# A change to a kernel

A Trainium2 kernel in Tile. Each change is traced through the code before it is run; then its result is given, and at the end why.

## The inputs

From the reference program:

~~~python
D_MODEL = 1024
BATCH = 1
SEQ = 128
DEPTH = 2
DEC_BATCH = 1
DEC_SEQ = 1024
PAST_LEN = 128
GRID_W = 64
D_FF = 4 * D_MODEL
EPS = 1e-6
D_RNN = D_MODEL // 2
RNN_BLOCKS = 8
RNN_BLOCK = D_RNN // RNN_BLOCKS
CONV_W = 4
LRU_C = 8.0
D_POOL = D_MODEL // 2
POOL_WINDOWS = (2, 4, 8, 16)
POOL_GROUP = D_POOL // len(POOL_WINDOWS)
N_HEADS = 16
QK_NOPE = 64
QK_ROPE = 32
V_HEAD = 64
Q_RANK = 384
KV_RANK = 256
ROPE_BASE = 10000.0
Q_BLOCK = 128
kernel_name = "hybrid_rglru_pool_mla_dit_step"
~~~

The reference program's inputs, by name, type and shape:

~~~text
x_prompt: float32 [1, 128, 1024]
x_sample: float32 [1, 1024, 1024]
state_l0_lru: float32 [1, 2, 512]
cache_l1_ckv: float32 [1, 128, 256]
cache_l1_kpe: float32 [1, 128, 32]
c: float32 [1, 1024]
c_ctx: float32 [1024]
l0_w_mod: float32 [1024, 6144]
l0_b_mod: float32 [6144]
l0_g_mix: float32 [1024]
l0_g_ffn: float32 [1024]
l0_w_in: float32 [1024, 1536]
l0_conv_w: float32 [4, 512]
l0_conv_b: float32 [512]
l0_lru_w_a: float32 [2, 8, 64, 64]
l0_lru_b_a: float32 [2, 512]
l0_lru_w_i: float32 [2, 8, 64, 64]
l0_lru_b_i: float32 [2, 512]
l0_lru_lam: float32 [2, 512]
l0_pool_w: float32 [4, 128, 128]
l0_pool_scale: float32 [512]
l0_w_out: float32 [1024, 1024]
l0_ffn_w1: float32 [1024, 4096]
l0_ffn_w2: float32 [4096, 1024]
l1_w_mod: float32 [1024, 6144]
l1_b_mod: float32 [6144]
l1_g_mix: float32 [1024]
l1_g_ffn: float32 [1024]
l1_w_in: float32 [1024, 672]
l1_g_q: float32 [384]
l1_w_qb: float32 [384, 1536]
l1_g_kv: float32 [256]
l1_w_kvb: float32 [256, 2048]
l1_w_out: float32 [1024, 1024]
l1_ffn_w1: float32 [1024, 4096]
l1_ffn_w2: float32 [4096, 1024]
g_final: float32 [1024]
~~~

## The kernel

This version passes the check below. Parts that the changes do not touch are left out, as marked.

~~~python
import numpy as np
import concourse.bass as bass
import concourse.tile as tile
from concourse import mybir
from concourse.masks import make_identity
F32 = mybir.dt.float32
F32R = mybir.dt.float32r
AF = mybir.ActivationFunctionType
OP = mybir.AluOpType
AX = mybir.AxisListType
PSUM = bass.MemoryType.PSUM
DRAM = bass.MemoryType.DRAM
_E = mybir.EngineType
MANUAL = {_E.PE, _E.DVE}
P = 128
D = 1024
KT = D // P
NS = 1024
NP = 128
T = NS + NP
CH = 384
NC = T // CH
SPLIT = NS - 2 * CH
Q = 288
NQ = T // Q
QS = NS - (NQ - 1) * Q
GAP = 8
TL = T + GAP
POFF = NS + GAP
LCH = [(0, 384), (384, 384), (768, 392)]
PADW = TL + 16
NK = T + NP
DFF = 4096
EPS = 1e-6
HEADS = 16
QR = 384
KVR = 256
SCALE = 96.0 ** -0.5
WINDOWS = (2, 4, 8, 16)
V_BMOD = [0, 48]
V_GMIX = [96, 112]
V_GFFN = [104, 120]
V_GFIN = 128
V_CW = 136
V_CB = 152
V_BA = 156
V_BI = 164
V_LAM = 172
V_PS = 180
V_H0 = 184
V_GQ = 192
V_GKV = 195
V_N = 200
LATE = (("A11", 0), ("A12", 1), ("S3", 5), ("A22", 4), ("S2", 3), ("S1", 6), ("S4", 2))
PLAIN = (14, 15)
SLOW = {5} | {5 + 15 * r // 2 + d for r in range(16) for d in (5, 7)}
SB, TB, GB, OB = 3, 3, 1, 1
ORDER = {"pe": "Q0 Q1 Q2 T0 T1 T2 P F", "act": "Y X H0 H1 E0 E1 E2 H2", "ve": "Y X M0 M1 M2 B L0 L1 L2"}
def body(tc, A, O):
    with tc.manual_schedule(engines={mybir.EngineType.PE}):
        emit(tc, A, O)
def emit(tc, A, O):
    nc = tc.nc
    act = nc.scalar.activation
    ve = nc.vector
    po = nc.gpsimd
    mm = nc.tensor.matmul
    def pool(name, bufs=1, side="left", space=None):
        kw = dict(name=name, bufs=bufs, reuse_waits="tile")
        if space is not None:
            kw["space"] = space
        if space != DRAM:
            kw["side"] = side
        else:
            kw.pop("reuse_waits")
        return tc.tile_pool(**kw)
    class Scope:
        def __init__(self, *a, **k):
            self.cm = pool(*a, **k)
            self.p = self.cm.__enter__()
            self.n = a[0]
            self.i = 0
        def t(self, shape, dt=F32, tag=None, bufs=None):
            self.i += 1
            nm = f"{self.n}_{tag or 't'}_{self.i}"
            kw = dict(name=nm)
            kw["tag"] = tag or nm
            if bufs is not None:
                kw["bufs"] = bufs
            return self.p.tile(list(shape), dt, **kw)
        def close(self):
            self.cm.__exit__(None, None, None)
    class Each:
        def __init__(self, name, side="left"):
            self.name, self.side, self.all = name, side, []
        def t(self, shape, dt=F32, tag=None, bufs=None):
            self.all.append(Scope(f"{self.name}{len(self.all)}", side=self.side))
            return self.all[-1].t(shape, dt, tag, bufs)
        def close(self):
            while self.all:
                self.all.pop().close()
# ... lines 102 to 107 left out
    def bank():
        return state["ps"].t([P, 512], tag="b", bufs=8)
    cond = cs.t([P, KT, 2])
    nc.sync.dma_start(cond, A["cond"])
# ... lines 112 to 126 left out
    sc_ffn = [cs.t([P, KT, 2]) for _ in range(2)]
    def split(hi, lo, src, eng=ve):
        if eng is None:
            po.tensor_scalar(hi, src, 1.0, 0.0, op0=OP.mult, op1=OP.add)
            eng = po
        else:
            act(hi, src, AF.Copy)
        eng.tensor_tensor(lo, src, hi.bitcast(F32), op=OP.subtract)
    def mm3(out, wh, wl, hh, hl, start, stop):
        mm(out, wh, hh, start=start, stop=False)
        mm(out, wh, hl, start=False, stop=False)
        mm(out, wl, hh, start=False, stop=stop)
    def load(src, cols=1024, scope=None, bufs=8):
        raw = (scope or wp).t([P, 1024], tag="at" if scope and bufs == 3 else "raw", bufs=bufs if scope else 3)
        nc.sync.dma_start(raw[:, :cols], src)
        return raw[:, :cols]
    def parts(raw, scope=None, tag="hl", bufs=3, eng=ve):
        s = scope or state["wl"]
        cols = raw.shape[-1]
        h = s.t([P, cols], F32R, tag=tag + "h", bufs=bufs)
        l = s.t([P, cols], F32R, tag=tag + "l", bufs=bufs)
        split(h, l, raw, eng=eng)
        return h, l
    def unit(src, cols=1024, scope=None, tag="hl", bufs=3, eng=ve):
        return parts(load(src, cols), scope, tag, bufs, eng)
    def mod_scale(l, which):
        o, g0, f0 = ((sc_mix, V_GMIX, 8), (sc_ffn, V_GFFN, 32))[which]
        g = vec[:, g0[l]:g0[l] + KT].unsqueeze(2).to_broadcast([P, KT, 2])
        ve.scalar_tensor_tensor(o[l], mod[l][:, f0:f0 + KT, :], 1.0, g, op0=OP.add, op1=OP.mult)
    def mod_steps(l, r, scope=None, bufs=8):
        pm = bank()
        ve.memset(pm, 0.0)
        for k in range(KT):
            raw = load(A[f"w_mod{l}"][k * P:(k + 1) * P, r * 1024:(r + 1) * 1024], scope=scope, bufs=bufs)
            for hf in range(2):
                g = 32 * (2 * (k % 2) + hf)
                mm(pm[g:g + 2, :], sil[:, k, :], raw[:, hf * 512:(hf + 1) * 512],
                   start=k < 2, stop=k >= KT - 2, tile_position=(0, g))
            yield
        row = (scope or wp).t([P, 512], tag="at" if scope and bufs == 3 else "raw", bufs=bufs if scope else 3)
        act(row, pm, AF.Copy)
        tp = bank()
# ... lines 169 to 178 left out
    def mod_slow(l, r, s, rs):
        acc = [s.t([P, CH], tag="acc", bufs=2) for _ in range(2)]
        for k in range(KT):
            if k % 3 == 0:
                raws = rs.t([P, 2, 2, Q], F32R, tag="at", bufs=3).rearrange("p a b q -> p (a b q)").bitcast(F32)
            raw = raws[:, k % 3 * CH:(k % 3 + 1) * CH]
            nc.sync.dma_start(raw, A[f"w_mod{l}"][k * P:(k + 1) * P, r * CH:(r + 1) * CH])
            for q in range(2):
                if k == 0:
                    ve.tensor_scalar(acc[q], raw, sil[:, k, q:q + 1], None, op0=OP.mult)
                else:
                    ve.scalar_tensor_tensor(acc[q], raw, sil[:, k, q:q + 1], acc[q], op0=OP.mult, op1=OP.add)
        pm = bank()
        ve.memset(pm, 0.0)
# ... lines 193 to 205 left out
    def run(*gens):
        for g in gens:
            for _ in g:
                pass
    def groups(c, ch=Q):
        cut = NS - c * ch
        return [(0, ch, 0)] if cut >= ch else [(0, cut, 0), (cut, ch, 1)]
    class Norm:
        def __init__(self, n, scope, ch=Q):
            self.n, self.s, self.ch = n, scope, ch
            self.acc, self.rs = {}, {}
        def square(self, c, x, eng=po, acc=None):
            if c not in self.acc:
                self.acc[c] = self.s.t([P, self.ch], tag="acc", bufs=2) if acc is None else acc
                act(self.acc[c], x, AF.Square)
            else:
                q = self.s.t([P, self.ch], tag="sq", bufs=2)
                act(q, x, AF.Square)
                eng.tensor_tensor(self.acc[c], self.acc[c], q, op=OP.add)
# ... lines 225 to 261 left out
    def tick(us):
        for g in list(ahead):
            g[1] -= us
            if g[1] <= 0:
                g[1] = next(g[0], None)
                if g[1] is None:
                    ahead.remove(g)
    def begin(g):
        ahead.append([g, next(g)])
    class Tail:
        def __init__(self, norm, x, apply=None, eng=lambda c, m: po, wait=(2.5,) * NQ):
            self.norm, self.x, self.apply, self.due, self.eng, self.wait = norm, x, apply, [], eng, wait
        def after(self, c, m):
            self.norm.square(c, self.x[c][:, m, :], self.eng(c, m))
            if m == KT - 1:
                begin(self.norm.stat(c, self.ready, wait=self.wait[c]))
        def ready(self, c):
            if self.apply:
                self.apply(c)
            else:
                self.due.append(c)
    def accum(x, b, m, c, gate, gap=0):
        for a, e, g in groups(c):
            o = gap if g else 0
            xv = x[c][:, m, a:e]
            done = ve.scalar_tensor_tensor(xv, b[:, a + o:e + o], gate[:, m, g:g + 1], xv, op0=OP.mult, op1=OP.add)
        return done.ins if hasattr(done, "ins") else done
    def project(u, hs, c):
        b = bank()
        wh, wl = u
        hh, hl = hs[c]
        n = hh.shape[-1]
        for k in range(KT):
            mm3(b[:, :n], wh[:, k * P:(k + 1) * P], wl[:, k * P:(k + 1) * P], hh[:, k, :], hl[:, k, :],
                k == 0, k == KT - 1)
        tick(n / 99)
        return b
    def chunk_pairs(s, n, ch=Q):
        return [(s.t([P, KT, ch], F32R), s.t([P, KT, ch], F32R)) for _ in range(n)]
    ht = Scope("ht")
    hs = chunk_pairs(ht, NC, CH)
# ... lines 303 to 307 left out
    def first_norm(c):
        for k in range(KT):
            nm.square(c, xin[c][:, k, :], eng=ve)
        yield from nm.stat(c)
        for k in range(KT):
            xv = xin[c][:, k, :]
            for a, b, g in groups(c, CH):
                ve.scalar_tensor_tensor(xv[:, a:b], xv[:, a:b], sc_mix[0][:, k, g:g + 1], nm.rs[c][:, a:b],
                                        op0=OP.mult, op1=OP.mult)
    def shifted(c):
        for k in range(KT):
            xv = xin[c][:, k, :]
            for a, b, g in groups(c, CH):
                sh = mod[0][:, k, g:g + 1]
                act(hs[c][0][:, k, a:b], xv[:, a:b], AF.Identity, bias=sh)
                ve.scalar_tensor_tensor(hs[c][1][:, k, a:b], xv[:, a:b], sh, hs[c][0][:, k, a:b].bitcast(F32),
                                        op0=OP.add, op1=OP.subtract)
    w0 = lambda m: unit(A["w_in0"][m])
    lam = vec[:, V_LAM:V_LAM + 8]
    kap = cs.t([P, 8])
# ... lines 328 to 332 left out
        ve.tensor_scalar(l2, l1, 1.0, None, op0=OP.add)
        ve.reciprocal(l3, l2)
        ve.tensor_scalar(l2, l1, -1.0, 1.0, op0=OP.mult, op1=OP.add)
        ve.tensor_tensor(l0, l2, l3, op=OP.mult)
        for _ in range(3):
            ve.tensor_tensor(l0, l0, l0, op=OP.mult)
        ve.tensor_scalar(l1, l0, 2.0, None, op0=OP.add)
        ve.reciprocal(l2, l1)
        ve.tensor_tensor(l1, l0, l2, op=OP.mult)
        ve.tensor_tensor(l2, l1, l1, op=OP.mult)
# ... lines 343 to 346 left out
        ve.tensor_tensor(l3, l3, l1, op=OP.mult)
        ve.tensor_scalar(l2, lam, -1.0, 0.0, op0=OP.mult, op1=OP.max)
        ve.scalar_tensor_tensor(kap, l3, 2.0, l2, op0=OP.mult, op1=OP.add)
        ve.tensor_scalar(kap, kap, 4.0, None, op0=OP.mult)
# ... lines 351 to 377 left out
    def evac(dst, off, b, c, f):
        act(dst[:, off + c * CH:off + c * CH + (CH if c < 2 else SPLIT)], b[:, :(CH if c < 2 else SPLIT)], f)
        if c == 2:
            act(dst[:, off + POFF:off + POFF + NP], b[:, SPLIT:CH], f)
    def pads(t, p0):
        po.memset(t[:, 0:p0], 0.0)
        po.memset(t[:, p0 + NS:p0 + POFF], 0.0)
        po.memset(t[:, p0 + TL:PADW], 0.0)
# ... lines 386 to 390 left out
    def first_units(*cm):
        for c, m in cm:
            evac(xr[m], 2, project(u3[m], hs, c), c, AF.Copy)
# ... lines 394 to 405 left out
    ns.close()
    u = w0(3)
    first_units((1, 1), (1, 2), (2, 0))
    sr = Scope("ring", side="right")
    sl = Scope("slots", side="right")
    ring = lambda: sr.t([P, TL], tag="r", bufs=8)
    cslot = lambda: sl.t([P, PADW], tag="c", bufs=3)
    pslot = lambda: sl.t([P, PADW], tag="p", bufs=3)
    def conv(m, xr):
        xc = cslot()[:, :TL]
        ve.tensor_scalar(xc, xr[:, 0:TL], vec[:, V_CW + m:V_CW + m + 1], vec[:, V_CB + m:V_CB + m + 1],
                         op0=OP.mult, op1=OP.add)
        for k in range(1, 4):
            ve.scalar_tensor_tensor(xc, xr[:, k:k + TL], vec[:, V_CW + 4 * k + m:V_CW + 4 * k + m + 1], xc,
                                    op0=OP.mult, op1=OP.add)
        return xc
    def gates(m, xc):
        xh = sl.t([P, TL], F32R, tag="xh", bufs=1)
        xl = sl.t([P, TL], F32R, tag="xl", bufs=1)
        split(xh, xl, xc)
        gh, gl = parts(load(A["w_gate"][m], 512), sl, "wg", 1)
        yield
        out = []
        for d in range(2):
            for g in range(2):
                wc = slice((2 * d + g) * P, (2 * d + g + 1) * P)
                bias = vec[:, (V_BA, V_BI)[g] + 4 * d + m:(V_BA, V_BI)[g] + 4 * d + m + 1]
                z = ring()
                for o, n in LCH:
                    b = bank()
                    mm3(b[:, :n], gh[:, wc], gl[:, wc], xh[:, o:o + n], xl[:, o:o + n], True, True)
                    act(z[:, o:o + n], b[:, :n], AF.Sigmoid, bias=bias)
                out.append(z)
        yield out
    def lru(m, xc, z):
        R, I = [z[0], z[2]], [z[1], z[3]]
        S = [ring() for _ in range(2)]
        Q = [ring() for _ in range(2)]
        for d in range(2):
            act(S[d], R[d], AF.Tanh, scale=kap[:, 4 * d + m:4 * d + m + 1])
        for d in range(2):
            act(R[d], R[d], AF.Exp, scale=kap2[:, 4 * d + m:4 * d + m + 1])
        for d in range(2):
            po.tensor_scalar(R[d], R[d], 1.0, 1.0, op0=OP.mult, op1=OP.add)
            ve.scalar_tensor_tensor(Q[d], S[d], 1.0, R[d], op0=OP.add, op1=OP.mult)
            ve.scalar_tensor_tensor(R[d], Q[d], -4.0, R[d], op0=OP.add, op1=OP.mult)
            po.tensor_scalar(Q[d], R[d], -0.5, -1.0, op0=OP.mult, op1=OP.add)
            po.tensor_tensor(I[d], I[d], xc, op=OP.mult)
        for d in range(2):
            act(S[d], S[d], AF.Sqrt)
        for d in range(2):
            ve.scalar_tensor_tensor(S[d], S[d], -0.5, R[d], op0=OP.mult, op1=OP.mult)
            ve.tensor_tensor(I[d], S[d], I[d], op=OP.mult)
            h = R[d]
            for a, e, init in ((0, NS, vec[:, V_H0 + 4 * d + m:V_H0 + 4 * d + m + 1]), (POFF, TL, 0.0)):
                r = slice(a, e) if d == 0 else slice(e - 1, a - 1 if a else None, -1)
                ve.tensor_tensor_scan(h[:, r], Q[d][:, r], I[d][:, r], init, op0=OP.mult, op1=OP.add)
        ve.tensor_copy(lst[:, m:m + 1], R[0][:, TL - 1:TL])
        ve.tensor_copy(lst[:, 4 + m:5 + m], R[1][:, POFF:POFF + 1])
        for a, e in ((0, NS), (POFF, TL)):
            ve.tensor_tensor(xr[m][:, a:e], R[0][:, a:e], R[1][:, a:e], op=OP.add)
    def rnn_out(m, y):
        act(y[:, :TL], y[:, :TL], AF.Gelu_apprx_tanh)
        for a, e in ((0, NS), (POFF, TL)):
            ve.tensor_tensor(xr[m][:, a:e], xr[m][:, a:e], y[:, a:e], op=OP.mult)
    def windows(g, pb):
        w = WINDOWS[g]
        tmp = [cslot(), cslot()]
        cur, k, n, i = pb, 1, PADW, 0
        while k < w:
            nx = tmp[i % 2]
            n -= k
            ve.tensor_tensor(nx[:, :n], cur[:, :n], cur[:, k:k + n], op=OP.add)
            cur, k, i = nx, 2 * k, i + 1
        s0 = 8 - w // 2
        for off, j in ((0, 0), (POFF, 0), (NS - 8, 8), (TL - 8, 8)):
            e = cur[:, s0 + off:s0 + off + 8]
            po.tensor_tensor(e, e, edge[:, g, j:j + 8], op=OP.mult)
        d = tmp[i % 2][:, :TL]
        ve.scalar_tensor_tensor(d, cur[:, s0:s0 + TL], 1.0 / w, pb[:, 8:8 + TL], op0=OP.mult, op1=OP.subtract)
        dh = sl.t([P, TL], F32R, tag="xh", bufs=1)
        dl = sl.t([P, TL], F32R, tag="xl", bufs=1)
        split(dh, dl, d)
        pw = parts(load(A["w_pool"][:, g * P:(g + 1) * P], P), sl, "pw", 1)
        yield
        for o, n in LCH:
            b = bank()
            mm3(b[:, :n], pw[0], pw[1],
                dh[:, o:o + n], dl[:, o:o + n], True, True)
            act(pb[:, o:o + n], b[:, :n], AF.Copy, scale=vec[:, V_PS + g:V_PS + g + 1])
        nc.sync.dma_start(pd[g][:, :NS], pb[:, :NS])
        nc.sync.dma_start(pd[g][:, NS:], pb[:, POFF:TL])
        yield
    mods = iter([s for r in (2, 3, 4, 5) for s in [(r, i) for i in range(KT + 1)]])
    mgen = {}
    def mod_bg(n):
        for _ in range(n):
            s = next(mods, None)
            if s is not None:
                if s[0] not in mgen:
                    mgen[s[0]] = mod_steps(0, s[0])
                next(mgen[s[0]])
    pd = dr.t([4, P, T])
    xcs, gl_, wnd = {}, {}, {}
    def before_gates(m):
        gl_[m] = gates(m, xcs[m])
        next(gl_[m])
    def recurrence(m):
        z = next(gl_[m])
        if m in (1, 2):
            next(wnd[4 - m])
        lru(m, xcs[m], z)
        if m < 3:
            xcs[m + 1] = conv(m + 1, xr[m + 1])
    HOOKS = {(3, 0): [(recurrence, 0), (before_gates, 1)], (10, 0): [(recurrence, 1)],
             (4, 0): [(next, 3), (before_gates, 2)], (9, 0): [(recurrence, 2)],
             (5, 0): [(next, 2), (before_gates, 3)], (8, 0): [(recurrence, 3), (next, 1)],
             (6, 0): [(next, 1), (next, 0)], (7, 0): [(next, 0)]}
    def hook(w, c):
        mod_bg(1 + (c == 2))
        for f, i in HOOKS.get((w, c), ()):
            f(wnd[i] if f is next else i)
    xcs[0] = conv(0, xr[0])
    before_gates(0)
    first_units((2, 1), (2, 2))
    order = (3, 11, 10, 4, 9, 5, 8, 6, 7)
    for i, w in enumerate(order):
        if i + 1 < len(order):
            un = w0(order[i + 1])
        else:
            us0 = [unit(A["l0_w_out"][k * P:(k + 1) * P, :]) for k in (7, 6)]
        if w == 3:
            dst, off = xr.setdefault(w, gslot()), 2
        elif w > 7:
            dst, off = pslot(), 8
            wnd[w - 8] = windows(w - 8, dst)
        else:
            dst, off = (cslot if w == 5 else pslot)(), 0
        if off:
            pads(dst, off)
        else:
            po.memset(dst[:, NS:POFF], 0.0)
        for c in range(NC):
            evac(dst, off, project(u, hs, c), c, AF.Copy)
            hook(w, c)
        if 3 < w < 8:
            rnn_out(w - 4, dst)
        u = un
    ys = xr
    mod_bg(99)
    sl.close()
    sr.close()
    ht.close()
    sw = Each("wo", "right")
    pair = lambda: (sw.t([P, D], F32R), sw.t([P, D], F32R))
    far = [pair() for _ in range(3)]
    late = [pair()]
    xs_ = Each("x")
    x = [xs_.t([P, KT, Q]) for _ in range(NQ)]
    nsc = Scope("nt")
    nm = Norm(D, nsc)
    first = []
    def ffn_up(l, f, **kw):
        return [unit(A[f"ffn1_{l}"][2 * f + j], **kw) for j in range(2)]
    def out_proj(rounds, gate, scope, tail, between, ready={}):
        for r, (ks, weights, source) in enumerate(rounds):
            us = weights()
            yt = {}
            for c in range(NQ):
                for k in ks:
                    if (k, c) in ready:
                        yt[k] = ready[k, c]
                        continue
                    yh = scope.t([P, Q], F32R, tag="yh", bufs=8)
                    yl = scope.t([P, Q], F32R, tag="yl", bufs=8)
                    for a, e, src in source(k, c):
                        split(yh[:, a:e], yl[:, a:e], src, eng=(po, ve)[k % 2])
                    yt[k] = (yh, yl)
                between(r, c)
                for m in range(KT):
                    b = bank()
                    for j, k in enumerate(ks):
                        mm3(b[:, :Q], us[j][0][:, m * P:(m + 1) * P], us[j][1][:, m * P:(m + 1) * P],
                            *yt[k], j == 0, j == len(ks) - 1)
                    tick(1.5)
                    accum(x, b, m, c, gate)
                    if r == len(rounds) - 1:
                        tail.after(c, m)
    def into(t, src, eng=ve):
        raw = load(src)
        split(t[0], t[1], raw, eng=eng)
        return t
    def right_sides(a):
        for o, p, q, op in ((2, 2, 3, OP.subtract), (3, 3, 0, OP.subtract), (0, 2, 0, OP.add), (1, 1, 0, OP.subtract)):
            po.tensor_tensor(a[:, :, o, :], a[:, :, p, :], a[:, :, q, :], op=op)
    def left_sides(quads, slots, low):
        sub = lambda o, p, q, op=OP.subtract: po.tensor_tensor(o, p, q, op=op)
        for name, _ in LATE:
            out = []
            for i, (a11, a12, a21, a22) in enumerate(quads):
                src = dict(A11=a11, A12=a12, A22=a22, S1=a11, S2=a22, S3=a21, S4=a12)[name]
                if name == "S3":
                    sub(a21, a11, a21)
                elif name == "S2":
                    sub(a22, a22, a21)
                elif name == "S1":
                    sub(a11, a22, a11, OP.add)
                elif name == "S4":
                    sub(a12, a12, a22)
                h, lo = next(slots)
                split(h, lo, src, eng=po if (name, i) in low else ve)
                out.append((h, lo))
            yield out
    def slots_of(pools):
        while True:
            for s in pools:
                h = s.t([P, 1024], F32R, tag="hlh", bufs=3 if s is state["wl"] else 2)
                lo = s.t([P, 1024], F32R, tag="hll", bufs=3 if s is state["wl"] else 2)
                for i in range(2):
                    yield h[:, i * 512:(i + 1) * 512], lo[:, i * 512:(i + 1) * 512]
    from_wp = lambda: wp.t([P, 1024], tag="raw", bufs=3)
    lone = lambda p: lambda: p.t([P, 1024], tag="raw", bufs=1)
    def down_quad(l, s, raws):
        r = [next(raws) for _ in range(2)]
        for j in range(2):
            nc.sync.dma_start(r[j], A[f"l{l}_ffn_w2"][(2 * s + j) * P:(2 * s + j + 1) * P, :])
        return r[0][:, :512], r[1][:, :512], r[0][:, 512:], r[1][:, 512:]
    def cycle(*makers):
        while True:
            for f in makers:
                yield f()
    DOWN_LOW = {(n, 1) for n, _ in LATE} | {("A12", 0), ("S4", 0)}
    def ffn(l, x, hs, hclose, tail, slow, then):
        fq = Scope(f"fq{l}", side="right")
        fw = Scope(f"fw{l}", side="right")
        fx = Scope(f"fx{l}", side="right")
        fu = Scope(f"fu{l}", side="right")
        gate = mod[l][:, 40:48, :]
        ns = DFF // 256
        four = lambda p, n=3: lambda: p.t([P, 2, 2, Q], F32R, tag="at", bufs=n)
        sg = slow(fu, fq)
        def up(s, c, w1):
            r = fu.t([P, 2, Q], tag="r", bufs=2)
            j, p = c % 2, 2 * (c % 2)
            for i in range(2):
                b = project(w1[i], hs, c)
                act(r[:, i ^ j, :], b[:, :Q], AF.Relu)
                if 8 * s + 2 * c + i in SLOW:
                    next(sg, None)
            n = 1 if j and s not in PLAIN else 2
            t = fu.t([P, 2, 2, Q], F32R, tag="ah", bufs=2)[:, :n]
            act(t[:, :, 0, :], r[:, :n, :], AF.Square)
            po.tensor_tensor(r, r, r, op=OP.mult)
            ve.tensor_tensor(t[:, :, 1, :], r[:, :n, :], t[:, :, 0, :].bitcast(F32), op=OP.subtract)
            nc.sync.dma_start(ad[s, c // 2][:, p:p + n], t.bitcast(F32))
            if s not in PLAIN:
                nc.sync.dma_start(ar[s, c // 2][:, p:p + 2], r)
        for s in range(ns):
            w1 = ffn_up(l, s) if s else [first.pop(0) for _ in range(2)]
            for c in range(NQ):
                up(s, c, w1)
        fu.close()
        hclose()
        def plain(slots, raws, ats):
            ws = []
            for s in PLAIN:
                q = down_quad(l, s, raws)
                for p, r in ((0, 2), (1, 3)):
                    w = []
                    for half in (q[p], q[r]):
                        h, lo = next(slots)
                        split(h, lo, half, eng=(po, ve)[len(w)])
                        w.append((h, lo))
                    ws.append(w)
            for c in range(NQ):
                ts = []
                p = 2 * (c % 2)
                for s in PLAIN:
                    t = next(ats)
                    nc.sync.dma_start(t.bitcast(F32), ad[s, c // 2][:, p:p + 2])
                    ts += [(t[:, i ^ c % 2, 0, :], t[:, i ^ c % 2, 1, :]) for i in range(2)]
                for m in range(KT):
                    b = bank()
                    cols = slice(m % 4 * P, (m % 4 + 1) * P)
                    for j in range(4):
                        wh, wl = ws[j][m // 4]
                        mm3(b[:, :Q], wh[:, cols], wl[:, cols], *ts[j], j == 0, j == 3)
                    tick(1.5)
                    accum(x, b, m, c, gate)
                    tail.after(c, m)
        fz = Scope(f"fz{l}", side="right")
        fb = Scope(f"fb{l}")
        fr = Scope(f"fr{l}")
        raws = cycle(*[from_wp] * 3, lone(fx), lone(fz))
        slots = slots_of([fw, fw, state["wl"], state["wl"], state["wl"]])
        ats = cycle(*[four(fq)] * 3, four(fr, 1))
        ae = Each(f"acc{l}")
        acc = {n: [ae.t([P, 4, Q]) for _ in range(2)] for n in ("A11", "S3", "A22", "S2", "S1", "S4", "A12")}
        def gated(c, half, src):
            for m in range(4):
                for a, e, q in groups(c):
                    act(src[:, m, a:e], src[:, m, a:e], AF.Copy, scale=gate[:, 4 * half + m, q:q + 1])
            xv = x[c][:, 4 * half:4 * half + 4, :]
            ve.tensor_tensor(xv, xv, src, op=OP.add)
        def collect(name, g):
            t = {n: a[g] for n, a in acc.items()}
            add = lambda e, o, p, q: e.tensor_tensor(t[o], t[p], t[q], op=OP.add)
            if name == "A12":
                add(ve, "A12", "A12", "A11")
            elif name == "S3":
                gated(2 * g, 0, t["A12"])
            elif name == "S2":
                add(ve, "S2", "S2", "A11")
                add(ve, "S3", "S3", "S2")
                add(ve, "A22", "A22", "S3")
            elif name == "S1":
                add(ve, "A11", "S3", "S1")
                add(ve, "S1", "S1", "S2")
                add(ve, "S4", "S4", "S1")
                gated(2 * g, 1, t["A22"])
            elif name == "S4":
                gated(2 * g + 1, 1, t["A11"])
                gated(2 * g + 1, 0, t["S4"])
        todo = [s for s in range(ns) if s not in PLAIN]
        for s in todo[::2]:
            end = s == todo[-2]
            cw = left_sides([down_quad(l, s + i, raws) for i in range(2)], slots, DOWN_LOW)
            right = []
            def direct(g, o):
                t = next(ats)
                nc.sync.dma_start(t.bitcast(F32), ad[s:s + 2, g, :, o, :, :].rearrange("s p h q -> p s h q"))
                return t
            begun = [direct(g, 0) for g in range(2)]
            for g in range(2):
                b = fb.t([P, 2, 4, Q], tag="b", bufs=2)
                nc.sync.dma_start(b, ar[s:s + 2, g].rearrange("s p o q -> p s o q"))
                right_sides(b)
                right.append(b)
            for name, o in LATE:
                ws = next(cw)
                for g in range(2):
                    if o > 2:
                        t = next(ats)
                        split(t[:, :, 0, :], t[:, :, 1, :], right[g][:, :, o - 3, :])
                    else:
                        t = begun[g] if o == 0 else direct(g, o)
                    for m in range(4):
                        b = bank()[:, :Q]
                        for j in range(2):
                            mm3(b, ws[j][0][:, m * P:(m + 1) * P], ws[j][1][:, m * P:(m + 1) * P],
                                t[:, j, 0, :], t[:, j, 1, :], j == 0, j == 1)
                        tick(0.8)
                        to = acc[name][g][:, m, :]
                        if s == todo[0]:
                            act(to, b, AF.Copy)
                        elif end and name == "S4":
                            accum(x, b, m, 2 * g + 1, gate)
                        else:
                            ve.tensor_tensor(to, b, to, op=OP.add)
                    if end:
                        collect(name, g)
        ae.close()
        fr.close()
        fb.close()
        fp = Scope(f"fp{l}", side="right")
        then()
        plain(slots_of([fw, state["wl"]]), raws, cycle(*[four(fq)] * 3, *[four(fp, 2)] * 2))
        for p in (fp, fz, fx, fw, fq):
            p.close()
    def enter_ffn(l, tail, hs):
        ap = lambda c: modulate(tail.norm, x, c, hs, l, True, spare=nsc)
        for c in tail.due:
            ap(c)
        tail.apply = ap
    ad = dr.t([DFF // 256, 2, P, 4, 2, Q])
    ar = dr.t([DFF // 256, 2, P, 4, Q])
    tail = Tail(nm, x, None, lambda c, m: ve, (5,) * 4)
    h0 = Each("ht0a")
    hs = chunk_pairs(h0, 2)
    bs = Scope("mix")
    def pooled(k, c):
        t = nsc.t([P, Q], tag=("xn", "sq")[k % 2], bufs=2)
        nc.sync.dma_start(t, pd[k - 4][:, c * Q:(c + 1) * Q])
        return [(0, Q, t)]
    def recurrent(k, c):
        return [(a, e, ys[k][:, c * Q + a + g * GAP:c * Q + e + g * GAP]) for a, e, g in groups(c)]
    wo = lambda k: A["l0_w_out"][k * P:(k + 1) * P, :]
    def load_x(r, c):
        if r == 0:
            for j in range(2):
                nc.sync.dma_start(x[c][:, 4 * j:4 * j + 4, :], A["x4"][c][:, 4 * j:4 * j + 4, :])
        elif c == 0:
            nc.sync.dma_start(O["lru"], lst)
        elif c == 1:
            first.extend(ffn_up(0, 0))
    out_proj([((7, 6, 5, 4), lambda: us0 + [into(late[0], wo(5)), unit(wo(4))], pooled),
              ((0, 1, 2, 3), lambda: [into(far[j], wo(j)) for j in range(3)] + [unit(wo(3))], recurrent)],
             mod[0][:, 16:24, :], bs, tail, load_x)
    bs.close()
    sw.close()
    sg.close()
    ht = Each("ht1")
    hs += chunk_pairs(ht, 2)
    enter_ffn(0, tail, hs)
    xd = dr.t([NQ, P, KT, Q])
    od = dr.t([D, T])
    rld = dr.t([HEADS, T])
    hin = []
    def spill(c):
        modulate(nm, x, c, hin, 1, False, spare=nsc)
        nc.sync.dma_start(xd[c], x[c])
    def slow(sc, rs):
        for r in range(16):
            yield from mod_slow(1, r, sc, rs)
            if r in (5, 13):
                mod_scale(1, r // 13)
    hx = Each("hin")
    def leave():
        ht.close()
        h0.close()
    ffn(0, x, hs, leave, Tail(nm, x, spill, lambda c, m: (po, ve)[c // 3], (14, 12, 10, 6)), slow,
        lambda: hin.extend(chunk_pairs(hx, 4)))
    hs = hin
    kv = Scope("kv", side="right")
    cvh = kv.t([P, 2, NK], F32R)
    cvl = kv.t([P, 2, NK], F32R)
    ld = Scope("l1", side="right")
    cqr = ld.t([P, 3, T])
    kpr = ld.t([P, T])[64:128]
    cvr = ld.t([P, 2, NK])
    nc.sync.dma_start(cvr[:, :, NS:NS + NP], A["cckv"])
    split(cvh[:, :, NS:NS + NP], cvl[:, :, NS:NS + NP], cvr[:, :, NS:NS + NP])
    nkv = Norm(KVR, nsc)
    nq = Norm(QR, nsc)
    def kv_pieces(c):
        return [(a, e, T if g else c * Q) for a, e, g in groups(c)]
    def kv_apply(c):
        for a, e, o in kv_pieces(c):
            for k in range(2):
                v = cvr[:, k, o:o + e - a]
                ve.scalar_tensor_tensor(v, v, vec[:, V_GKV + k:V_GKV + k + 1], nkv.rs[c][:, a:e],
                                        op0=OP.mult, op1=OP.mult)
                split(cvh[:, k, o:o + e - a], cvl[:, k, o:o + e - a], v, eng=po)
    def q_scaled(c):
        for k in range(3):
            v = cqr[:, k, c * Q:(c + 1) * Q]
            ve.scalar_tensor_tensor(v, v, gq[:, k:k + 1], nq.rs[c], op0=OP.mult, op1=OP.mult)
    qacc = first_kv = first_q = None
    for m0 in (0, 3):
        us = [unit(A["w_in1"][m0 + j]) for j in range(3)]
        for c in range(NQ):
            cols = slice(c * Q, (c + 1) * Q)
            for j in range(3):
                b = project(us[j], hs, c)
                if m0 == 0 and j == 0:
                    act(kpr[:, cols], b[:64, :Q], AF.Copy)
                elif m0 == 0:
                    for a, e, o in kv_pieces(c):
                        act(cvr[:, j - 1, o:o + e - a], b[:, a:e], AF.Copy)
                    nkv.square(c, cvr[:, j - 1, c * Q:(c + 1) * Q] if c < NQ - 1 else b[:, :Q])
                else:
                    act(cqr[:, j, cols], b[:, :Q], AF.Copy)
                    if c == NQ - 1 and j == 0:
                        first_kv = load(A["w_kvb"][0])
                        first_q = load(A["w_qb"][0], 768)
                        qacc = wp.t([P, 1024], tag="raw", bufs=3)[:, :Q]
                    nq.square(c, b[:, :Q], ve if c == NQ - 1 else po, qacc)
            begin(nkv.stat(c, kv_apply) if m0 == 0 else nq.stat(c, q_scaled, inplace=c == NQ - 1))
    nc.sync.dma_start(O["ckv"], cvr[:, :, T:NK])
    nc.sync.dma_start(O["kpe"], kpr[:32, NS:T])
    hx.close()
    nsc.close()
    xs_.close()
    state["wl"].close()
    ab = Each("att")
    cqh = ab.t([P, 3, T], F32R)
    cql = ab.t([P, 3, T], F32R)
    wkv, wq, vraw, vt, qt = {}, {}, {}, {}, {}
    bw, bq, bv = Scope("wkv"), Scope("wq"), Scope("vr")
    def kv_weights(g, raw, eng):
        wkv[g] = parts(raw, bw, "wkv", 1, eng)
    def q_weights(g, raw, eng):
        wq[g] = parts(raw, bq, "wq", 1, eng)
    kv_weights(0, first_kv, ve)
    q_weights(0, first_q, ve)
    state["g"] = bank
    def v_proj(q4, t):
        wh, wl = wkv[q4]
        if t == 0:
            vraw[q4] = bv.t([P, NK // P, 256], tag="vr", bufs=1)
        b = state["g"]()
        for i in range(2):
            ts_ = slice((2 * t + i) * P, (2 * t + i + 1) * P)
            for k in range(2):
                vs = slice(k * 512 + 256, k * 512 + 512)
                mm3(b[:, i * 256:(i + 1) * 256], cvh[:, k, ts_], cvl[:, k, ts_], wh[:, vs], wl[:, vs],
                    k == 0, k == 1)
        yield
        act(vraw[q4][:, 2 * t:2 * t + 2, :], b.rearrange("p (a b) -> p a b", a=2), AF.Copy)
    def v_split(h):
        src = vraw[h // 4][:, :, (h % 4) * 64:(h % 4 + 1) * 64]
        vt[h] = aw.t([P, NK // P, P], F32R, tag="v", bufs=2)
        po.tensor_scalar(vt[h][:, :, 0:64], src, 1.0, 0.0, op0=OP.mult, op1=OP.add)
        po.tensor_tensor(vt[h][:, :, 64:128], src, vt[h][:, :, 0:64].bitcast(F32), op=OP.subtract)
    def k_proj(p2, c, eng=None):
        wh, wl = wkv[p2 // 2]
        pr = 2 * (p2 % 2)
        o = slice(c * 256, (c + 1) * 256)
        b = state["g"]()
        for k in range(2):
            ws = slice(k * 512 + (p2 % 2) * P, k * 512 + (p2 % 2) * P + P)
            mm3(b[:, :256], wh[:, ws], wl[:, ws], cvh[:, k, o], cvl[:, k, o], k == 0, k == 1)
        yield
        half = [b[64 * i:64 * i + 64, :256] for i in range(2)]
        if eng is None:
            raw = aw.t([64, 2, 256], tag="qf", bufs=1)
            for i in range(2):
                act(raw[:, i, :], half[i], AF.Copy)
            half = [raw[:, i, :] for i in range(2)]
        for i in range(2):
            kh, kl = (t[0:64, o] for t in kt_[pr + i])
            split(kh, kl, half[i], eng=eng)
    def q_proj(h, c, eng=po):
        wh, wl = wq[h // 2]
        b = state["g"]()
        for k in range(3):
            ws = slice(k * 256 + (h % 2) * P, k * 256 + (h % 2) * P + P)
            mm3(b[:, :CH], wh[:, ws], wl[:, ws], cqh[:, k, c * CH:(c + 1) * CH], cql[:, k, c * CH:(c + 1) * CH],
                k == 0, k == 2)
        yield
        qf = (aw or n2).t([P, CH], tag="qf", bufs=1)
        ve.tensor_tensor(qf, b[:, :CH], tab[:, c * CH:(c + 1) * CH], op=OP.mult)
        qh = (aw or aq).t([P, CH], F32R, tag="qh", bufs=4 if aw else 1)
        ql = (aw or aq).t([P, CH], F32R, tag="ql", bufs=4 if aw else 1)
        split(qh, ql, qf, eng=eng)
        qt[h, c] = (qh, ql)
    SCH = [(0, CH, CH), (CH, CH, CH), (2 * CH, CH, CH)]
    class Block:
        def __init__(self, h, blk):
            self.h, self.blk = h, blk
            self.chunks = SCH if blk < 8 else [(NS, 256, P)]
            self.n = len(self.chunks)
            self.nks = (3, 3, 3) if blk < 8 else (1,)
            self.mx = aw.t([P, 4], tag="mx", bufs=4)
            self.sc, self.pt, self.tp = {}, {}, {}
        def score(self, i):
            o, w, u = self.chunks[i]
            q = qt[self.h, self.blk // 3]
            kk = kt_[(self.h // 2 % 2) * 2 + self.h % 2]
            qs = slice(self.blk % 3 * P, (self.blk % 3 + 1) * P)
            b = sbank("s", SB)
            mm3(b[:, :w], q[0][:, qs], q[1][:, qs], kk[0][:, o:o + w], kk[1][:, o:o + w], True, True)
            self.sc[i] = (b[:, w - u:w], u)
        def top(self, i):
            ve.tensor_reduce(self.mx[:, i:i + 1], self.sc[i][0], axis=AX.X, op=OP.max)
        def bias(self):
            self.nb = aw.t([P, 1], tag="nb", bufs=4)
            ve.tensor_reduce(self.nb, self.mx[:, 0:self.n], axis=AX.X, op=OP.max, negate=True)
        def exp(self, i):
            if i < self.n:
                v, w = self.sc[i]
                self.pt[i] = aw.t([P, CH], tag="p", bufs=5)
                act(self.pt[i][:, :w], v, AF.Exp, bias=self.nb,
                    accum_out=lsum[:, self.h, self.blk, i:i + 1])
        def transpose(self, g):
            nk = self.nks[g]
            b = sbank("t", TB)
            for i in range(nk):
                nc.tensor.transpose(b[:, i * P:(i + 1) * P], self.pt[g][:, i * P:(i + 1) * P], ident)
            self.tp[g] = b[:, :nk * P].rearrange("p (a q) -> p a q", a=nk)
        def high(self, g, hi, j):
            act(hi[g][:, :self.nks[g], j * P:(j + 1) * P], self.tp[g], AF.Copy)
        def rest(self, g, hi, lo, j):
            s_ = (slice(None), slice(0, self.nks[g]), slice(j * P, (j + 1) * P))
            ve.tensor_tensor(lo[g][s_], self.tp[g], hi[g][s_].bitcast(F32), op=OP.subtract)
# ... lines 981 to 983 left out
        def half(part):
            for k in range(nk):
                kt = k if nk > 1 else 9
                mm(b[:, :n], v[:, kt, :], part[k // 3][:, k % 3, :n],
                   start=part is hi and k == 0, stop=part is lo and k == nk - 1)
# ... lines 989 to 1011 left out
    kq = n2.t([P, NS])[64:128]
    ks = n2.t([P, NS])[64:128]
    ve.tensor_tensor(kq, kpr[:, :NS], tab[64:128, :NS], op=OP.mult)
    for r in (0, 32):
        act(ks[r:r + 32], kq[32 - r:64 - r], AF.Copy)
        nc.sync.dma_start(kp[r:r + 32, NS:NS + NP], A["ckpe"])
        ve.tensor_copy(kp[r:r + 32, T:NK], kpr[:32, NS:T])
    ve.tensor_tensor(kp[:, :NS], kq, ks, op=OP.add)
    split(kt_[0][0][64:128, :], kt_[0][1][64:128, :], kp)
    def rope_rows(j):
        for i in range(2):
            ve.tensor_copy(kt_[j][i][64:128, 0:1], kt_[0][i][64:128, 0:1].bitcast(F32))
            po.tensor_scalar(kt_[j][i][64:128, :], kt_[0][i][64:128, :].bitcast(F32), 1.0, 0.0, op0=OP.mult, op1=OP.add)
    def split_q(c):
        cols = slice(c * CH, (c + 1) * CH)
        for k in range(3):
            split(cqh[:, k, cols], cql[:, k, cols], cqr[:, k, cols], eng=(po, ve)[k % 2])
    split_q(0)
    split_q(1)
# ... lines 1031 to 1044 left out
    def sbank(tag, bufs):
        return pS.t([P, 512], tag=tag, bufs=bufs)
    state["g"] = lambda: sbank("g", GB)
    def row_sums(k):
        lt = cs.t([P, 18], tag="lt", bufs=2)
        ve.tensor_reduce(lt.rearrange("p (h b) -> p h b", h=2), lsum[:, 2 * k:2 * k + 2], axis=AX.X, op=OP.add)
        ve.reciprocal(lt, lt)
        yield
        b = state["g"]()
        nc.tensor.transpose(b[:18, :P], lt, ident)
        yield
        lrow = (of or aw).t([18, P], tag="lr", bufs=1 if of else 2)
        act(lrow, b[:18, :P], AF.Copy)
        nc.sync.dma_start(rld[2 * k:2 * k + 2, :].rearrange("h (b q) -> (h b) q", q=P), lrow)
    def plan():
        at = {(0, 0): (q_proj, 0, 1), (0, 3): (q_proj, 0, 2)}
# ... lines 1061 to 1064 left out
        for p2 in range(1, HEADS // 2):
            h = 2 * p2 - 2
            ks = ((h, 0), (h, 2), (h, 3), (h, 5), (h + 1, 0)) if p2 % 2 == 0 else (
                (h, 2), (h, 4), (h + 1, 1), (h + 1, 2), (h + 1, 5))
            for c, s in enumerate(ks):
                at[s] = (k_proj, p2, c)
            if p2 % 2 == 0:
                for t, s in enumerate(((h, 4), (h, 6), (h + 1, 1), (h + 1, 2), (h + 1, 6))):
                    at[s] = (v_proj, p2 // 2, t)
        return at
    def merge(ops, deps):
        seqs = [[t for t in o.split() if t in ops] for o in ORDER.values()]
        done = set()
        while any(seqs):
# ... lines 1079 to 1089 left out
    def normalised(k, c, f, rl, eng):
        cols = slice(c * Q, (c + 1) * Q)
        nc.sync.dma_start(f, od[k * P:(k + 1) * P, cols])
        for j in range(2):
            nc.sync.dma_start(rl[64 * j:64 * j + 64, :], rld[2 * k + j:2 * k + j + 1, cols].to_broadcast([64, Q]))
        eng.tensor_tensor(f, f, rl, op=OP.mult)
    first_heads = {}
    def prepare(k):
        f, rl = pre.t([P, Q], tag="f", bufs=1), pre.t([P, Q], F32R)
        yh = pre.t([P, Q], F32R)
        normalised(k, 0, f, rl.bitcast(F32), po)
        split(yh, rl, f, eng=po)
        first_heads[k, 0] = yh, rl
    def attention():
        nonlocal pre
        steps = [(h, blk) for h in range(HEADS) for blk in range(9)]
        at = plan()
# ... lines 1107 to 1122 left out
        for i, (h, blk) in enumerate(steps):
            if blk == 0 and h % 4 == 1 and h + 3 < HEADS:
                rk = load(A["w_kvb"][(h + 3) // 4])
            if blk == 0 and h % 2 == 0 and h + 2 < HEADS:
                rq = load(A["w_qb"][(h + 2) // 2], 768)
            nxt = Block(*steps[i + 1]) if i + 1 < len(steps) else None
            if blk == 8 or blk % 2 == 0:
# ... lines 1130 to 1222 left out
    of = Scope("of", side="right")
    bs = Scope("mix1", side="right")
    sw = Each("wo1", "right")
    far = [pair() for _ in range(3)]
    wo = lambda k: A["l1_w_out"][k * P:(k + 1) * P, :]
    def heads(k, c):
        f = of.t([P, Q], tag="of", bufs=3)
        rl = of.t([P, Q], tag="rl", bufs=3)
        normalised(k, c, f, rl, ve)
        return [(0, Q, f)]
    def load_x(r, c):
        if r == 0:
            nc.sync.dma_start(x[c], xd[c])
            if c == 0:
                run(last_sums)
        elif c == 1:
            first.extend(ffn_up(1, 0))
    out_proj([((0, 1, 2, 3), lambda: [into(early, wo(0), None)] + [unit(wo(k), eng=None) for k in (1, 2, 3)], heads),
              ((4, 5, 6, 7), lambda: [into(far[j], wo(4 + j)) for j in range(3)] + [unit(wo(7))], heads)],
             mod[1][:, 16:24, :], bs, tail, load_x, first_heads)
    sw.close()
    bs.close()
    of.close()
    pre.close()
# ... lines 1247 to 1250 left out
    def gain(c):
        for k in range(KT):
            xv = x[c][:, k, :]
            act(xv, xv, AF.Copy, scale=vec[:, V_GFIN + k:V_GFIN + k + 1])
    def finish(c):
        for k in range(KT):
            xv = x[c][:, k, :]
            (po if c == NQ - 2 or c == NQ - 1 and k in (0, 3) else ve).tensor_tensor(xv, xv, nm.rs[c], op=OP.mult)
            if k % 2:
                nc.sync.dma_start(O["y"][c][:, k - 1:k + 1, :], x[c][:, k - 1:k + 1, :])
    def done(c):
        gain(c)
        finish(c)
    class Last(Tail):
        def after(self, c, m):
            if c < NQ - 1:
                return super().after(c, m)
            xv = self.x[c][:, m, :]
            if m == 0:
                self.acc = nsc.t([P, Q], tag="acc", bufs=2)
                act(self.acc, xv, AF.Square)
                return
            q = nsc.t([P, Q], tag="sq", bufs=2)
            act(q, xv, AF.Square)
            if m < KT - 1:
                ve.tensor_tensor(self.acc, self.acc, q, op=OP.add)
                return
            gain(c)
            b = bank()[:, :Q]
            mm(b, ones, self.acc, start=True, stop=False)
            mm(b, ones, q, start=False, stop=True)
            nm.rs[c] = nsc.t([P, Q], tag="rs", bufs=2)
            act(nm.rs[c], b, AF.Sqrt, bias=epst, scale=1.0 / D)
            ve.reciprocal(nm.rs[c], nm.rs[c])
            finish(c)
# ... lines 1286 to 1296 left out
def _cols(v):
    return np.asarray(v).reshape(-1, P).T
def _units(w):
    k, m = w.shape
    return np.ascontiguousarray(w.reshape(k // P, P, m // P, P).transpose(2, 1, 0, 3).reshape(m // P, P, -1))
def layout(i):
    f = np.float32
    i = {k: np.asarray(v) for k, v in i.items()}
    A = {}
# ... lines 1306 to 1311 left out
    def put(o, a):
        a = _cols(a)
        v[:, o:o + a.shape[1]] = a
# ... lines 1315 to 1355 left out
    nope, pe = wq[..., :64], wq[..., 64:]
    parts = []
    for h in range(HEADS):
        parts.append(np.concatenate([nope[:, h], pe[:, h], pe[:, h][:, swap]], 1))
    wq = np.stack(parts, 1).reshape(3, P, HEADS // 2, 256)
    A["w_qb"] = np.ascontiguousarray(wq.transpose(2, 1, 0, 3).reshape(HEADS // 2, P, 768))
    wk = i["l1_w_kvb"].reshape(2, P, 4, 4, 2, 64)
# ... lines 1363 to 1375 left out
    A["rope"] = np.concatenate([one, cos, sin])
    return A
OUTS = {"y": (NQ, P, KT, Q), "lru": (P, 8), "ckv": (P, 2, NP), "kpe": (32, NP)}
def unlayout(r):
    y = np.asarray(r["y"]).transpose(2, 1, 0, 3).reshape(D, T).T
    lru = np.asarray(r["lru"]).T.reshape(1, 2, 512)
    ckv = np.asarray(r["ckv"]).transpose(2, 1, 0).reshape(1, NP, KVR)
    kpe = np.asarray(r["kpe"]).T[None]
    c = np.ascontiguousarray
    return c(y[None, NS:]), c(y[None, :NS]), c(lru), c(ckv), c(kpe)
def kernel(**inputs):
    import concourse.bacc as bacc
    from concourse.bass_utils import run_bass_kernel_spmd
    nc = bacc.Bacc("TRN2", target_bir_lowering=False, num_devices=1)
    arrays = {k: np.ascontiguousarray(v) for k, v in layout(inputs).items()}
    A = {k: nc.dram_tensor("in_" + k, v.shape, mybir.dt.from_np(v.dtype), kind="ExternalInput").ap()
         for k, v in arrays.items()}
    O = {k: nc.dram_tensor("out_" + k, s, F32, kind="ExternalOutput").ap() for k, s in OUTS.items()}
    with tile.TileContext(nc, schedule_with_timeline_sim=True) as tc:
        body(tc, A, O)
    r = run_bass_kernel_spmd(nc, [{"in_" + k: v for k, v in arrays.items()}], core_ids=[0])
    return unlayout({k: r.results[0]["out_" + k] for k in OUTS})
~~~

## The check

Each version is built for the chip and then run in the instruction-level simulator with its race detector on. The run must end, and the outputs must be finite and agree with the reference within bounds. A version can fail by a data race, a semaphore race, a deadlock, NaN or inf, wrong values, a read of memory that it has not written, or a refusal by the build. The simulator fills memory that was never written with NaN and refuses most reads of bytes that still belong to an earlier tile. Tile gives a tile its slot at its first write; tiles of one tag take their slots in the order in which the code first writes them, while other ready work may be reordered; a deadlock over slots is found when the kernel is built. The race detector takes semaphore waits and drains, with what follows from them, as order. Queue order serves between TensorE's matmuls and transposes, except in the row-tile case below; on another engine it does not order a compute instruction's write after an earlier compute instruction's read, whatever the distance. It also counts as data races, when nothing orders them, two engines on one PSUM bank and 32-partition quadrant, reads included; two matmuls from different row tiles of one tiling mode into one bank and quadrant; and two Pool instructions in which different Q7 cores both read or both write the same 16 partitions, the cores being counted from each operand's start partition. A wait on an engine's compute instruction covers its earlier compute instructions. Most reads of SBUF or PSUM bytes last written under another tensor's name are refused, padding included.

## Change 1, to the kernel above

~~~diff
--- before.py
+++ after.py
@@ -568,19 +568,23 @@
     def ffn_up(l, f, **kw):
         return [unit(A[f"ffn1_{l}"][2 * f + j], **kw) for j in range(2)]
     def out_proj(rounds, gate, scope, tail, between, ready={}):
+        def parted_rows(ks, source, c):
+            yt = {}
+            for k in ks:
+                if (k, c) in ready:
+                    yt[k] = ready[k, c]
+                    continue
+                yh = scope.t([P, Q], F32R, tag="yh", bufs=6)
+                yl = scope.t([P, Q], F32R, tag="yl", bufs=6)
+                for a, e, src in source(k, c):
+                    split(yh[:, a:e], yl[:, a:e], src, eng=(po, ve)[k % 2])
+                yt[k] = (yh, yl)
+            return yt
         for r, (ks, weights, source) in enumerate(rounds):
+            early_rows = parted_rows(ks, source, 0) if r == 0 else None
             us = weights()
-            yt = {}
             for c in range(NQ):
-                for k in ks:
-                    if (k, c) in ready:
-                        yt[k] = ready[k, c]
-                        continue
-                    yh = scope.t([P, Q], F32R, tag="yh", bufs=8)
-                    yl = scope.t([P, Q], F32R, tag="yl", bufs=8)
-                    for a, e, src in source(k, c):
-                        split(yh[:, a:e], yl[:, a:e], src, eng=(po, ve)[k % 2])
-                    yt[k] = (yh, yl)
+                yt = early_rows if r == c == 0 else parted_rows(ks, source, c)
                 between(r, c)
                 for m in range(KT):
                     b = bank()
@@ -798,7 +802,7 @@
             nc.sync.dma_start(O["lru"], lst)
         elif c == 1:
             first.extend(ffn_up(0, 0))
-    out_proj([((7, 6, 5, 4), lambda: us0 + [into(late[0], wo(5)), unit(wo(4))], pooled),
+    out_proj([((7, 6, 5, 4), lambda: us0 + [parts(load(wo(k), scope=bs, bufs=2)) for k in (5, 4)], pooled),
               ((0, 1, 2, 3), lambda: [into(far[j], wo(j)) for j in range(3)] + [unit(wo(3))], recurrent)],
              mod[0][:, 16:24, :], bs, tail, load_x)
     bs.close()
~~~

### Trace

1. The diff, hunk by hunk.
   - Hunk 1, `out_proj`: the splitting of rows into `yh`/`yl` moves into `parted_rows`. Tags `yh` and `yl` go from 8 to 6 slots of [P, 288] F32R. For r == 0, c == 0 the rows are parted before `weights()`.
   - Hunk 2, first `out_proj` call: weights 5 and 4 become `parts(load(wo(k), scope=bs, bufs=2))`. This touches a new tag `raw` in pool `mix` (2 slots of [P, 1024]) and tags `hlh`/`hll` of `state["wl"]`. `late[0]` is no longer written.

2. Names. `parted_rows` takes `ks, source, c` and closes over `ready`, `scope`, `split`, `po`, `ve`, all set before the call. Its `yt` is local and returned. `early_rows if r == c == 0` is a dict in that one case. The lambda's `bs` is looked up when `weights()` runs. At that moment it is `Scope("mix")`, since the rebinding to `mix1` comes much later. Every name resolves.

3. Does moving the c = 0 rows earlier read anything unwritten? The source in round 0 is `pooled`, which loads `pd[k - 4]` by DMA into `nsc` tags `xn`/`sq`. `pd` is stored in `windows` before `out_proj` starts, and Tile tracks the DRAM tile `pd`. The `nsc` tiles have two slots per tag, and k = 7, 6, 5, 4 uses sq, xn, sq, xn, so two per tag. Each is consumed by its own splits, with no PE involvement. The producers stand earlier in the text, which closes this.

4. Are six `yh` slots enough for four rows a chunk? Chunk 0 takes slots 0–3. Chunk 1 needs 4, 5, 0, 1, and slots 0, 1 free after the last chunk 0 matmul (m = 7) that reads them. Those matmuls precede chunk 1's in PE order and do not need chunk 1's rows. Chunk 2 takes 2, 3, 4, 5: slots 2, 3 come free with chunk 0 and slots 4, 5 with chunk 1. There is less overlap but no cycle. In round 1 the order repeats after round 0's last chunk. In the layer 1 call, `ready` supplies some c = 0 rows, which only lowers the demand. The tag is sound at six.

5. The new `raw` tag. `load` evaluates `tag="at" if scope and bufs == 3 else "raw"`; with `bufs=2` this gives `raw` in `mix` with two slots. Two loads, one per slot: each is written by a DMA from `A["l0_w_out"]` and read by the `act` and `eng` halves of `split`. All reads follow the write, and SBUF operands are legal for ScalarE and VectorE. No reuse occurs at all.

6. Space. `mix` gains 2 × 4096 = 8192 bytes and loses 2 tags × 2 slots × 1152 = 4608 bytes, so it grows by 3584 bytes per partition. The total cannot be formed from the printed lines, since the constants and some slots are left out. The growth is small.

7. The `hl` slots. `parts(raw, scope=None, tag="hl", bufs=3)` with no scope uses `state["wl"]`, tags `hlh` and `hll`, three slots each. How many of the round 0 weights live there now? In the last trip of the `order` loop (w = 7), `u` holds one slot, say slot A. `us0 = [unit(...) for k in (7, 6)]` takes the other two, B for weight 7 and C for weight 6. The projections of w = 7 then finish and free slot A.

8. Before the change, `into(late[0], wo(5))` split weight 5 into the separate `late` pair, and `unit(wo(4))` took slot A. That used three `hl` slots for weights 7, 6 and 4, which fits.

9. After the change, `weights()` runs `parts` for k = 5 and then k = 4.
   - k = 5: `h = s.t([P, cols], F32R, tag=tag + "h", bufs=bufs)` is first written by `act(hi, src, AF.Copy)`. The next slot in turn is A, free after the w = 7 projections. Fine.
   - k = 4: the fourth tile since `u` falls on a tag with three slots, all occupied by weights 7, 6 and 5. Its first write needs one of them, the oldest being B with weight 7.

10. When is slot B released? Weight 7 is `us[0]`, read by `mm3(b[:, :Q], us[j][0][...], ...)` at j = 0 for every m in 0..7 and every c in 0..3. The release follows the matmul at c = 3, m = 7. Weights 6 and 5 are `us[1]` and `us[2]`, equally read up to c = 3, m = 7.

11. Can the PE get there without weight 4? At c = 0, m = 0 the loop issues j = 0, 1, 2 and then j = 3, which reads `us[3]`, weight 4. `body` puts the PE under `manual_schedule`, so its instructions keep the written order: the j = 3 matmul of c = 0, m = 0 stands before every matmul of m = 1 and later. It waits for the split of weight 4. That split waits for a slot. The slot waits for matmuls at c = 3, m = 7, which stand behind the waiting matmul. The circle is closed: PE(c = 0, m = 0, j = 3) → split of weight 4 → release of weight 7 → PE(c = 3, m = 7).

12. Could `state["wl"]` be a different pool with more room at that point? Between the loop and the `out_proj` call, the printed lines close `sl`, `sr` and `ht` and open `wo`, `x`, `nt`, `ht0a` and `mix`; none assigns `state["wl"]`. `slots_of` states `bufs=3 if s is state["wl"]` for the same `hlh`/`hll` tags, which agrees with three. The `scope=bs` in the new call goes only to `load`, not to `parts`, so the split halves do not land in `mix`.

13. Round 1 and the unused `late`. Round 1 puts three weights in `far` and `unit(wo(3))` in one `hl` slot, which would be fine by itself. The `late` tiles are never written and never read, so no stale bytes arise from them.

14. Weighing. The wait circle over `hlh`/`hll` holds on every schedule, because the PE order is fixed and four weights live through the whole round need four slots where three exist. Deadlocks over slots are found when the kernel is built, so no data is ever computed. The only rival is running out of space by the 3584 added bytes, which the printed lines do not establish. The forecast is a deadlock found at build.

Verdict before the run: it deadlocks (chance of passing: 3 in 100).

### Result

The version deadlocked.

~~~text
DeadlockException: Deadlock detected!
Tile wl_hlh_31_2427 (needed by I-2429, InstActivation from kernel.py::133) is waiting for a slot of tag 'hlh' of pool 'wl' (bufs=3); all of that tag's slots are held by wl_hlh_25_2188, wl_hlh_27_2194, wl_hlh_29_2421.
Tile nt_sq_11_2697 (needed by I-2698, InstDMACopy from kernel.py::792) is waiting for a slot of tag 'sq' of pool 'nt' (bufs=2); all of that tag's slots are held by nt_sq_7_2559, nt_sq_9_2685.
Tile mix_yh_15_2557 (needed by I-2561, InstActivation from kernel.py::133) is waiting for a slot of tag 'yh' of pool 'mix' (bufs=6); all of that tag's slots are held by mix_yh_11_2545, mix_yh_13_2551, mix_yh_1_2395, mix_yh_3_2401, mix_yh_5_2407, mix_yh_7_2413.
Tile nt_xn_12_2703 (needed by I-2704, InstDMACopy from kernel.py::792) is waiting for a slot of tag 'xn' of pool 'nt' (bufs=2); all of that tag's slots are held by nt_xn_10_2691, nt_xn_8_2565.
Tile w_raw_65_4142 (needed by I-4143, InstDMACopy from kernel.py::141) is waiting for a slot of tag 'raw' of pool 'w' (bufs=3); all of that tag's slots are held by w_raw_62_2979, w_raw_63_3153, w_raw_64_3159.
If the tiles on a line above must be live at the same time, raise bufs= for their tag or give some of them another tag.
  line 1398, in kernel: with tile.TileContext(nc, schedule_with_timeline_sim=True) as tc:
~~~

## Trying a fix

Steps 9 to 11 found this fault. Tile `wl_hlh_31_2427` is weight 4's high half; the holders `wl_hlh_25_2188`, `wl_hlh_27_2194` and `wl_hlh_29_2421` are weights 7, 6 and 5. Weight 5's halves must leave `hlh`/`hll`; the unused `late[0]` pair can take them.

~~~diff
--- before.py
+++ after.py
@@ -596,6 +596,6 @@
                     if r == len(rounds) - 1:
                         tail.after(c, m)
-    def into(t, src, eng=ve):
-        raw = load(src)
+    def into(t, src, eng=ve, **kw):
+        raw = load(src, **kw)
         split(t[0], t[1], raw, eng=eng)
         return t
@@ -803,5 +803,6 @@
         elif c == 1:
             first.extend(ffn_up(0, 0))
-    out_proj([((7, 6, 5, 4), lambda: us0 + [parts(load(wo(k), scope=bs, bufs=2)) for k in (5, 4)], pooled),
+    out_proj([((7, 6, 5, 4), lambda: us0 + [into(late[0], wo(5), scope=bs, bufs=2),
+                                            parts(load(wo(4), scope=bs, bufs=2))], pooled),
               ((0, 1, 2, 3), lambda: [into(far[j], wo(j)) for j in range(3)] + [unit(wo(3))], recurrent)],
              mod[0][:, 16:24, :], bs, tail, load_x)
~~~

Weights 7, 6 and 4 now fill the three `hl` slots and weight 5 lies in `late[0]`, so the first chunk no longer waits for the last. Six `yh` slots free four per finished chunk, and the raw pieces of `mix` are never reused. The remaining risk is space: `mix` stays 3584 bytes per partition above the passing kernel, beside a `late` pair that is written again. That total rests partly on left-out lines but likely fits. Chance of passing: 86 in 100.

The patched version passed the check.

The pass confirms that three `hl` slots suffice once weight 5 lies in `late[0]`, and that the space holds, which the forecast could only call likely. The patched version was not run on a chip. The patch cures the fault for the check. It gives up one part of the change, weight 5 in the shared `hlh`/`hll` tags; the early rows, the six slots and both raw loads in `mix` stay. No run tested the `into` hunk alone.

## Why change 1 failed

The deciding rule comes from the check's account of slots and from `manual_schedule` in `body`: tiles of one tag that one round reads in its first chunk and again through its last need one slot each, since the PE keeps its written order. Before the change, `into(late[0], wo(5))` kept one of the four weights out of the three-slot tags.

On a chip. The build stops while the instructions are being ordered, so no program exists and nothing reaches a chip.

The trace in hindsight. The forecast was right. Step 9 decided it by counting four live weights against three slots, and step 11 closed the circle through the fixed PE order; both hold. Step 12 could not see the left-out lines that set `state["wl"]`; the message's pool `wl` with bufs=3 confirms its reading. Step 4's claim that six `yh` slots suffice is borne out by the patched version, which leaves `parted_rows` alone; the `yh` line of the message is a consequence of the stall. Step 6's space doubt, 8192 − 4608 = 3584 bytes, is settled too, since the patched version keeps two `raw` slots in `mix` and six of each row tag. The runs showed no second fault.

To carry over. When a change sends a tile from its own buffer to a shared tag, count the tiles of that tag that must be live at the same time and compare with `bufs`. Check also which of nested calls a `scope` argument really reaches.
